# A change to a kernel

A Trainium2 kernel in Tile. Each change is traced through the code before it is run; then its result is given, and at the end why.

## The inputs

From the reference program:

~~~python
D_MODEL = 2048
BATCH = 1
SEQ = 256
DEPTH = 2
DEC_BATCH = 1
DEC_SEQ = 32
PAST_LEN = 128
CHUNK = 64
H_R = 8
DK = D_MODEL // 16
DV = D_MODEL // 8
QKW = H_R * DK
RV = H_R * DV
D_MLP = D_MODEL
G_MLP = 8
DG = D_MLP // G_MLP
GMLP_CHUNK = 128
ROPE_BASE = 10000.0
EPS = 1e-6
IN_SIZES = (QKW, QKW, RV, RV, D_MLP, D_MLP, D_MLP, D_MODEL, D_MODEL)
N_IN = QKW * 2 + RV * 2 + D_MLP * 3 + D_MODEL * 2
kernel_name = "retention_gmlp_gated_stream_step"
_drawn_inputs = setup_inputs
def setup_inputs(seed: int = 0) -> dict:
    key = jax.random.key(seed)
    ks = jax.random.split(key, 14)
    f32 = jnp.float32
    nrm = lambda k, shape, scale: jax.random.normal(k, shape, f32) * scale
    return {
        "x_prompt": nrm(ks[0], (BATCH, SEQ, D_MODEL), 1.0),
        "x_sample": nrm(ks[1], (DEC_BATCH, DEC_SEQ, D_MODEL), 1.0),
        "state_ret": nrm(ks[2], (DEPTH, DEC_BATCH, H_R, DK, DV), 0.5),
        "norm_g": 1.0 + nrm(ks[3], (DEPTH, D_MODEL), 0.02),
        "w_in": nrm(ks[4], (DEPTH, D_MODEL, N_IN), D_MODEL ** -0.5),
        "ws": nrm(ks[5], (DEPTH, G_MLP, GMLP_CHUNK, GMLP_CHUNK), GMLP_CHUNK ** -0.5),
        "ws_b": 1.0 + nrm(ks[6], (DEPTH, G_MLP, GMLP_CHUNK), 0.1),
        "ln_g": 1.0 + nrm(ks[7], (DEPTH, D_MLP), 0.02),
        "ln_b": nrm(ks[8], (DEPTH, D_MLP), 0.01),
        "w_ret_out": nrm(ks[9], (DEPTH, RV, D_MODEL), RV ** -0.5),
        "w_mlp_out": nrm(ks[10], (DEPTH, D_MLP, D_MODEL), D_MLP ** -0.5),
        "w_o": nrm(ks[11], (DEPTH, D_MODEL, D_MODEL), D_MODEL ** -0.5),
        "final_g": 1.0 + nrm(ks[12], (D_MODEL,), 0.02),
    }
def setup_inputs(seed=0):
    import zlib
    import numpy as np
    out = dict(_drawn_inputs(seed))
    spreads = {}
    factors = {'ln_g': 7.794, 'ln_b': 15.597, 'final_g': 8.454}
    for name, (base, spread) in spreads.items():
        noise = np.random.default_rng([zlib.crc32(name.encode()), seed]).standard_normal(out[name].shape)
        drawn = base * np.exp(spread * noise) if base else spread * noise
        out[name] = __import__('jax').numpy.asarray(drawn.astype(out[name].dtype))
    for name, factor in factors.items():
        out[name] = (out[name] * factor).astype(out[name].dtype)
    return out
~~~

## The kernel

This version passes the check below.

~~~python
from contextlib import ExitStack
import numpy as np
import concourse.bass as bass
import concourse.tile as tile
from concourse import mybir
from concourse._compat import with_exitstack
F32 = mybir.dt.float32
F32R = mybir.dt.float32r
I32 = mybir.dt.int32
AF = mybir.ActivationFunctionType
ALU = mybir.AluOpType
P = 128
DM = 2048
DEPTH = 2
TP = 256
TS = 32
T = TP + TS
PAST = 128
NK = DM // P
NPR = DM // 256
H = 8
DK = 128
EPS = 1e-6
BLK = (0, 128, 160)
TOK = ((0, 128), (1, 128), (2, 32))
Q0, K0, V0, GR0, U0, VM0, GM0, AR0, AM0 = 0, 4, 8, 16, 24, 32, 40, 48, 56
W_RET, W_MLP, W_O = 64, 72, 80
NPAIRS = 88
KP = 4
NPC = NK // KP
LOOK = 3
WARM = 10
RAW = 4
@with_exitstack
def trunk(ctx: ExitStack, tc: tile.TileContext, a, o):
    nc = tc.nc
    V, S, PE = nc.vector, nc.scalar, nc.tensor
    sb = ctx.enter_context(tc.tile_pool(name="sb", bufs=1))
    psw = ctx.enter_context(tc.tile_pool(name="psw", bufs=2, space=bass.MemoryType.PSUM))
    psx = ctx.enter_context(tc.tile_pool(name="psx", bufs=4, space=bass.MemoryType.PSUM))
    dr = ctx.enter_context(tc.tile_pool(name="dr", bufs=1, space=bass.MemoryType.DRAM))
    ctx.enter_context(tc.manual_schedule())
    def st(shape, tag, dt=F32, bufs=1):
        return sb.tile(shape, dt, tag=tag, name=tag, bufs=bufs)
    def aux():
        return psx.tile([P, 512], F32, tag="aux", name="aux")
    xs = dr.tile([P, NK, T], F32, name="xs", tag="xs")
    ident = st([P, P], "ident")
    ones = st([P, 4], "ones")
    cos = st([P, T], "cos")
    sin = st([P, T], "sin")
    kdec = st([P, H, 3], "kdec")
    qdec = st([P, H, TS], "qdec")
    ng = st([P, DEPTH, NK], "ng")
    fg = st([P, NK], "fg")
    zero = st([P, P], "wsr", bufs=2)
    qdh = [st([P, P], f"qdh{i}", F32R) for i in range(2)]
    qdl = [st([P, P], f"qdl{i}", F32R) for i in range(2)]
    w2s = [st([P, P], f"w2s{i}", F32R) for i in range(2)]
    mvl = st([P, 3, 2], "mvl")
    rst = st([P, 3], "rstok")
    def load(dst, src):
        nc.sync.dma_start(out=dst, in_=src)
    def rsqrt(src, n, tag):
        v = st([P, n], tag + "v", bufs=2)
        V.tensor_scalar(out=v, in0=src, scalar1=EPS, scalar2=None, op0=ALU.add)
        return newton(v, n, tag)
    def newton(v, n, tag, wide=None):
        y = st([P, n], tag + "y", bufs=2)
        t = st([P, n], tag + "t", bufs=2)
        V.tensor_scalar(out=t.bitcast(I32), in0=v.bitcast(I32), scalar1=1, scalar2=None,
                        op0=ALU.logical_shift_right)
        V.tensor_scalar(out=y.bitcast(I32), in0=t.bitcast(I32), scalar1=-1, scalar2=0x5F3759DF,
                        op0=ALU.mult, op1=ALU.add)
        for i in range(3):
            V.scalar_tensor_tensor(out=t, in0=y, scalar=-0.5, in1=y, op0=ALU.mult, op1=ALU.mult)
            V.tensor_tensor(out=t, in0=t, in1=v, op=ALU.mult)
            if i == 2 and wide is not None:
                shape = [P, n, wide.shape[2]]
                V.scalar_tensor_tensor(out=wide, in0=t.unsqueeze(2).to_broadcast(shape), scalar=1.5,
                                       in1=y.unsqueeze(2).to_broadcast(shape), op0=ALU.add, op1=ALU.mult)
                return wide
            V.scalar_tensor_tensor(out=y, in0=t, scalar=1.5, in1=y, op0=ALU.add, op1=ALU.mult)
        return y
    def to_hi(src, hi):
        S.copy(out=hi, in_=src)
    def to_lo(src, hi, lo):
        V.tensor_tensor(out=lo, in0=src, in1=hi.bitcast(F32), op=ALU.subtract)
    def mm3(out, lh, ll, rh, rl, start=True, stop=True):
        PE.matmul(out, lh, rh, start=start, stop=False)
        PE.matmul(out, lh, rl, start=False, stop=False)
        PE.matmul(out, ll, rh, start=False, stop=stop)
    HALF = slice(64, 128)
    ODD = (slice(32, 64), slice(96, 128))
    def fourfold(x):
        z4 = st([P, 2, P], "z4")
        S.copy(out=z4.rearrange("p j (r t) -> p j r t", r=4),
               in_=x[:, :, TP:T].unsqueeze(2).to_broadcast([P, 2, 4, TS]))
        return z4
    class Set:
        def __init__(self, phys):
            self.phys = phys
            self.hi, self.lo = [None] * NPR, [None] * NPR
        def alloc(self, c):
            self.hi[c] = st([P, 2, T], f"{self.phys}h{c}", F32R)
            self.lo[c] = st([P, 2, T], f"{self.phys}l{c}", F32R)
            return self.hi[c], self.lo[c]
    state = {}
    def prep_hi(hs, c, x, g):
        hi, lo = hs.alloc(c)
        for jj in range(2):
            kt = 2 * c + jj
            S.activation(out=hi[:, jj], in_=x[:, jj], func=AF.Copy, scale=g[:, kt:kt + 1])
    def prep_lo(hs, c, x, g):
        hi, lo = hs.hi[c], hs.lo[c]
        for jj in range(2):
            kt = 2 * c + jj
            V.scalar_tensor_tensor(out=lo[:, jj], in0=x[:, jj], scalar=g[:, kt:kt + 1],
                                   in1=hi[:, jj].bitcast(F32), op0=ALU.mult, op1=ALU.subtract)
    def add_sq(c, x):
        if c == 0:
            state["acc2"] = st([P, 2, T], "acc2")
            S.activation(out=state["acc2"], in_=x, func=AF.Square)
            yield
        else:
            sq = st([P, 2, T], "z", bufs=3)
            S.activation(out=sq, in_=x, func=AF.Square)
            yield
            V.tensor_tensor(out=state["acc2"], in0=state["acc2"], in1=sq, op=ALU.add)
    def rs_gen(last=None):
        acc = state["acc2"][:, 0]
        parts = [acc]
        if last is None:
            V.tensor_tensor(out=acc, in0=acc, in1=state["acc2"][:, 1], op=ALU.add)
            x4 = st([P, P], "wsr", bufs=2)
            V.tensor_copy(out=x4.rearrange("p (r t) -> p r t", r=4),
                          in_=acc[:, TP:T].unsqueeze(1).to_broadcast([P, 4, TS]))
            yield
            yield
        else:
            parts.append(last)
        p = aux()
        PE.matmul(p[:, 0:3], ident, ones[:, 1:4], start=True, stop=False)
        for n, x in enumerate(parts):
            for b in range(3):
                t = x4 if b == 2 and last is None else x[:, BLK[b]:BLK[b] + P]
                PE.matmul(p[:, b:b + 1], t, ones[:, 0:1],
                          start=False, stop=(n == len(parts) - 1 and b == 2))
        v = st([P, 3], "rsv")
        V.tensor_scalar(out=v, in0=p[:, 0:3], scalar1=1.0 / DM, scalar2=EPS, op0=ALU.mult, op1=ALU.add)
        yb = newton(v, 3, "rs", st([P, 3, P], "z", bufs=3))
        yield
        yield
        p = aux()
        PE.matmul(p[:, 0:128], yb[:, 0], ident, start=True, stop=True)
        PE.matmul(p[:, 128:256], yb[:, 1], ident, start=True, stop=True)
        PE.matmul(p[:, 256:288], yb[:, 2], ident[:, 96:128], start=True, stop=True)
        if last is not None:
            state["rs"] = p[:, 0:T]
        else:
            rs = st([P, T], "rsb")
            S.copy(out=rs, in_=p[:, 0:T])
            S.copy(out=rst, in_=yb[:, :, 0])
            yield
            state["rs"] = rs
            cr, sr = st([P, T], "cosr"), st([P, T], "sinr")
            V.tensor_tensor(out=cr, in0=cos, in1=rs, op=ALU.mult)
            V.tensor_tensor(out=sr, in0=sin, in1=rs, op=ALU.mult)
            state["cr"], state["sr"] = cr, sr
    def bc2(x):
        return x.unsqueeze(1).to_broadcast([P, 2, T])
    def scaled(ps, tag="z", bufs=3):
        z = st([P, 2, T], tag, bufs=bufs)
        V.tensor_tensor(out=z, in0=ps[:, :, 0:T], in1=bc2(state["rs"]), op=ALU.mult)
        return z
    def put_tokens(zt, src):
        V.transpose(out=zt[:, :, 0:8], in_=src[:, :, 0:TP].rearrange("p j (b t) -> p j b t", t=TS))
        V.transpose(out=zt[:, :, 8:12], in_=src[:, :, TP:T].unsqueeze(2).to_broadcast([P, 2, 4, TS]))
    def write_blocks(zt):
        zd = dr.tile([24, 32, 4, 32], F32, name="zd", tag="zd", bufs=3)
        for q in range(4):
            load(zd[:, :, q].rearrange("x t c -> t x c"), zt[32 * q:32 * q + 32])
        return zd
    def read_blocks(zd, dst):
        load(dst, zd.rearrange("(y b) t a c -> (b t) y (a c)", b=4))
    def write_tokens(zt):
        return write_blocks(zt.rearrange("p j b c -> p (j b) c"))
    def read_tokens(zd, dst):
        read_blocks(zd, dst.rearrange("p j b c -> p (j b) c"))
    def halves2(p):
        return p.rearrange("p (j c) -> p j c", j=2)
    def evac_vm(l, c, ps):
        if state.get("vml") != l:
            state["vml"] = l
            state["bst"] = st([P, 3, NPR, 6], "bst")
        bst = state["bst"]
        zt = st([P, 2, 12, TS], "zt")
        put_tokens(zt, ps)
        zd = write_tokens(zt)
        yield
        yield
        if c == 0:
            state["vmt"] = st([P, NPR, 2, 3, P], "vmacc")
        vmt = state["vmt"]
        read_tokens(zd, vmt[:, c])
        yield
        yield
        while "rs" not in state:
            yield
        for b in range(3):
            S.activation(out=vmt[:, c, :, b], in_=vmt[:, c, :, b], func=AF.Gelu, scale=rst[:, b:b + 1])
        yield
        for b in range(3):
            V.bn_stats(out=bst[:, b, c], in_=vmt[:, c, :, b])
        if c == NPR - 1:
            for b in range(3):
                V.bn_aggr(out=mvl[:, b], in_=bst[:, b].rearrange("p a s -> p (a s)"))
            state["ln"] = rsqrt(mvl[:, :, 1], 3, "ln")
    def load_sgu(l, g):
        if g == NPR:
            return
        lg, lb = st([P, 416], "c0", bufs=2)[:, 0:256], st([P, 256], "c1", bufs=2)
        load(lg, a["ln_g"][l, g].partition_broadcast(P))
        load(lb, a["ln_b"][l, g].partition_broadcast(P))
        bs = st([P, 384], "wh", bufs=2)[:, 0:T]
        load(bs, a["ws_b"][l, g].partition_broadcast(P))
        wr = st([P, P], "wsr", bufs=2)
        load(wr, a["ws"][l, g])
        wq = st([P, TS], "wsq", bufs=2)
        load(wq, a["ws_s"][l, g])
        state["sgu", g] = (lg, lb, bs, wr, wq)
    def sgu_gen(l, g):
        if g == 0:
            load_sgu(l, 0)
        lg, lb, bs, wr, wq = state.pop(("sgu", g))
        while "ln" not in state:
            yield
        if g == 0:
            yield
        vmt, r = state["vmt"], state["ln"]
        if g == NPR - 1:
            state.pop("ln")
        V.memset(wr[64:128, 0:64], 0.0)
        w2 = st([P, 2, P], "wsp", F32R)
        to_hi(wr, w2[:, 0])
        wsk = st([P, TS], "wsk", F32R, bufs=2)
        to_hi(wq, wsk)
        for b in range(3):
            x = vmt[:, g, :, b]
            V.scalar_tensor_tensor(out=x, in0=x, scalar=mvl[:, b, 0:1], in1=halves2(lg),
                                   op0=ALU.subtract, op1=ALU.mult)
            V.scalar_tensor_tensor(out=x, in0=x, scalar=r[:, b:b + 1], in1=halves2(lb),
                                   op0=ALU.mult, op1=ALU.add)
            if b == 0:
                yield
                to_lo(wr, w2[:, 0], w2[:, 1])
                for q in ODD:
                    to_lo(wq[q], wsk[q], wsk[q])
        yield
        vh, vl = st([P, 2, 3, P], "vh", F32R, bufs=2), st([P, 2, 2, P], "vl", F32R, bufs=2)
        to_hi(vmt[:, g], vh)
        load(halves2(o["gv"][l, :, g * 256:g * 256 + 256]), vmt[0:TS, g, :, 2])
        load_sgu(l, g + 1)
        yield
        to_lo(vmt[:, g, :, 0:2], vh[:, :, 0:2], vl)
        to_lo(vmt[HALF, g, :, 2], vh[HALF, :, 2], vh[HALF, :, 2])
        yield
        while ("u", g) not in state:
            yield
        sg = st([P, 2, T], "rqh")
        ps_ = aux()
        for d in range(2):
            p = aux().rearrange("p (b h i) -> p b h i", b=2, h=2)
            for b in range(2):
                PE.matmul(p[:, b], vh[:, d, b], w2, start=True, stop=False)
                PE.matmul(p[:, b, 0], vl[:, d, b], w2[:, 0], start=False, stop=True)
            PE.matmul(ps_[:, d * TS:d * TS + TS], vh[:, d, 2], wsk, start=True, stop=True)
            x = sg[:, d, 0:TP].rearrange("p (b i) -> p b i", b=2)
            V.tensor_tensor(out=x, in0=p[:, :, 1], in1=bs[:, 0:TP].rearrange("p (b i) -> p b i", b=2), op=ALU.add)
            V.tensor_tensor(out=x, in0=p[:, :, 0], in1=x, op=ALU.add)
        V.tensor_tensor(out=sg[:, :, TP:T], in0=ps_[:, 0:2 * TS].rearrange("p (d i) -> p d i", d=2),
                        in1=bs[:, TP:T].unsqueeze(1).to_broadcast([P, 2, TS]), op=ALU.add)
        V.tensor_tensor(out=sg, in0=sg, in1=state.pop(("u", g)), op=ALU.mult)
        state["s", g] = sg
    def evac_u(l, g, ps):
        z = scaled(ps, "zu", 2)
        S.activation(out=z, in_=z, func=AF.Gelu)
        yield
        state["u", g] = z
    def evac_gm(l, g, ps):
        z = scaled(ps)
        S.activation(out=z, in_=z, func=AF.Silu)
        yield
        while ("s", g) not in state:
            yield
        V.tensor_tensor(out=z, in0=z, in1=state.pop(("s", g)), op=ALU.mult)
        hi, lo = state["mg"].alloc(g)
        to_hi(z, hi)
        yield
        to_lo(z, hi, lo)
    def evac_am(l, c, ps):
        z = scaled(ps)
        S.activation(out=z, in_=z, func=AF.Sigmoid)
        state["sig", c] = z
        return
        yield
    SIG = (("rqh", 1), ("rql", 1), ("rkh", 1), ("rkl", 1), ("zu", 2), ("zu", 2), ("z", 3), ("z", 3))
    def evac_ar(l, c, ps):
        z = scaled(ps, *SIG[c])
        S.activation(out=z, in_=z, func=AF.Sigmoid)
        state["sig", c] = z
        return
        yield
    def evac_mlp(l, c, ps):
        if c == 0:
            t = st([P, 8 * 768], "vmacc")
            n = NPR * 2 * T
            state["acc"] = t[:, 0:n].rearrange("p (c j t) -> p c j t", c=NPR, j=2)
            state["rows"] = t[:, n:n + 1536].rearrange("p (n j b c) -> p n j b c", n=2, j=2, b=3)
        V.tensor_tensor(out=state["acc"][:, c], in0=ps[:, :, 0:T], in1=state.pop(("sig", c)), op=ALU.mult)
        return
        yield
    def rotary(ps, tag, key):
        cr, sr = state["cr"], state["sr"]
        r = st([P, 2, T], "zu", bufs=2)
        t = st([P, 2, T], "z", bufs=3)
        V.tensor_tensor(out=r, in0=ps[:, :, 0:T], in1=bc2(cr), op=ALU.mult)
        bh = [64, 2, T]
        V.tensor_tensor(out=t[0:64], in0=ps[64:128, :, 0:T],
                        in1=sr[64:128].unsqueeze(1).to_broadcast(bh), op=ALU.mult)
        yield
        V.tensor_tensor(out=t[64:128], in0=ps[0:64, :, 0:T],
                        in1=sr[0:64].unsqueeze(1).to_broadcast(bh), op=ALU.mult)
        V.tensor_tensor(out=r, in0=r, in1=t, op=ALU.add)
        hi, lo = st([P, 2, T], tag + "h", F32R), st([P, 2, T], tag + "l", F32R)
        to_hi(r, hi)
        yield
        to_lo(r, hi, lo)
        state[key] = r, hi, lo
    def pre_q(l, hp):
        for h in (2 * hp, 2 * hp + 1):
            d = st([P, 416], "c0", bufs=2)
            load(d, a["dmask"][h])
            state["d", h] = d
            s0 = st([P, 256], "c1", bufs=2)
            load(s0, a["s0"][l, h])
            state["s0", h] = s0
    def evac_q(l, hp, ps):
        yield from rotary(ps, "rq", "q")
    def evac_k(l, hp, ps):
        yield from rotary(ps, "rk", "k")
        r, rh, rl = state["k"]
        q, qh, ql = state["q"]
        r4 = fourfold(r)
        zt = st([P, 2, 12, TS], "zt")
        put_tokens(zt, r)
        zd = write_tokens(zt)
        yield
        kf = state["rows"][:, 0]
        for jj in range(2):
            h = 2 * hp + jj
            p, p2 = aux(), aux()
            j0, j1 = slice(0, 128), slice(128, 256)
            mm3(p[:, 0:256], rh[:, jj, j0], rl[:, jj, j0], qh[:, jj, 0:256], ql[:, jj, 0:256])
            mm3(p[:, 256:384], rh[:, jj, j1], rl[:, jj, j1], qh[:, jj, j1], ql[:, jj, j1])
            PE.matmul(p2[:, 0:TS], r4[:, jj], q[:, jj, TP:T], start=True, stop=True)
            d = state.pop(("d", h))
            w = st([P, 2 * T], "z", bufs=3)
            V.tensor_tensor(out=w[:, 0:384], in0=p[:, 0:384], in1=d[:, 0:384], op=ALU.mult)
            V.tensor_tensor(out=w[:, 384:416], in0=p2[:, 0:TS], in1=d[:, 384:416], op=ALU.mult)
            V.tensor_tensor(out=w[:, 416:448], in0=q[:, jj, TP:T], in1=qdec[:, h], op=ALU.mult)
            wh, wl = st([P, 384], "wh", F32R, bufs=2), st([P, 384], "wl", F32R, bufs=2)
            w2 = w2s[jj][:, 0:TS]
            parts = ((w[:, 0:384], wh, wl), (w[:, 416:448], qdh[jj][:, 0:TS], qdl[jj][:, 0:TS]),
                     (w[HALF, 384:416], w2[HALF], w2[HALF]))
            for src, hi, lo in parts[:2]:
                to_hi(src, hi)
            to_hi(w[:, 384:416], w2)
            yield
            for src, hi, lo in parts:
                to_lo(src, hi, lo)
            state["w", h] = (wh, wl)
            if jj == 0:
                read_tokens(zd, kf)
        yield
        kh, kl = st([P, 2, 3, P], "kdh", F32R), st([P, 2, 2, P], "kdl", F32R)
        for jj in range(2):
            for b in range(3):
                dc = kdec[:, 2 * hp + jj, b:b + 1]
                S.activation(out=kh[:, jj, b], in_=kf[:, jj, b], func=AF.Copy, scale=dc)
        for jj in range(2):
            for b in range(3):
                q = HALF if b == 2 else slice(0, P)
                V.scalar_tensor_tensor(out=kl[:, jj, b] if b < 2 else kh[q, jj, b], in0=kf[q, jj, b],
                                       scalar=kdec[q, 2 * hp + jj, b:b + 1],
                                       in1=kh[q, jj, b].bitcast(F32), op0=ALU.mult, op1=ALU.subtract)
        state["kd"] = (kh, kl)
    def evac_v(l, h, ps):
        jj = h % 2
        zt = st([P, 2, 12, TS], "zt")
        put_tokens(zt, ps)
        s0 = state.pop(("s0", h))
        s0h, s0l = st([P, 256], "s0h", F32R), st([P, 256], "s0l", F32R)
        to_hi(s0, s0h)
        zd = write_tokens(zt)
        yield
        to_lo(s0, s0h, s0l)
        yield
        vf = state["rows"][:, 1 - jj]
        read_tokens(zd, vf)
        yield
        yield
        vh, vl = st([P, 2, 3, P], "vh", F32R, bufs=2), st([P, 2, 2, P], "vl", F32R, bufs=2)
        for b in range(3):
            S.activation(out=vh[:, :, b], in_=vf[:, :, b], func=AF.Copy, scale=rst[:, b:b + 1])
        yield
        for b in range(2):
            V.scalar_tensor_tensor(out=vl[:, :, b], in0=vf[:, :, b], scalar=rst[:, b:b + 1],
                                   in1=vh[:, :, b].bitcast(F32), op0=ALU.mult, op1=ALU.subtract)
        for q in ODD:
            V.scalar_tensor_tensor(out=vh[q, :, 2], in0=vf[q, :, 2], scalar=rst[q, 2:3],
                                   in1=vh[q, :, 2].bitcast(F32), op0=ALU.mult, op1=ALU.subtract)
        yield
        while ("w", h) not in state or "kd" not in state:
            yield
        wh, wl = state.pop(("w", h))
        kh, kl = state["kd"]
        if jj:
            state.pop("kd")
        po, pq = aux(), aux()
        v0, v1, u0, u1 = vh[:, :, 0], vh[:, :, 1], vl[:, :, 0], vl[:, :, 1]
        pa, pb, pc = halves2(po[:, 0:256]), halves2(po[:, 256:512]), pq[:, 0:256]
        mm3(pa, wh[:, 0:128], wl[:, 0:128], v0, u0)
        mm3(pb, wh[:, 128:256], wl[:, 128:256], v0, u0, stop=False)
        mm3(pb, wh[:, 256:384], wl[:, 256:384], v1, u1, start=False)
        PE.matmul(halves2(pc), w2s[jj], vh[:, :, 2], start=True, stop=False)
        mm3(pc, qdh[jj], qdl[jj], s0h, s0l, start=False)
        bst = st([P, 3, 6], "gst", bufs=2)
        mv = st([P, 3, 2], "mvg", bufs=2)
        src = (po[:, 0:256], po[:, 256:512], pq[:, 0:256])
        for b in range(3):
            V.bn_stats(out=bst[:, b], in_=src[b])
        for b in range(3):
            V.bn_aggr(out=mv[:, b], in_=bst[:, b])
        y = rsqrt(mv[:, :, 1], 3, "gn")
        nb = st([P, 3], "gnb", bufs=2)
        V.scalar_tensor_tensor(out=nb, in0=mv[:, :, 0], scalar=-1.0, in1=y, op0=ALU.mult, op1=ALU.mult)
        yield
        on = st([P, 3, 256], "on")
        for b in range(3):
            S.activation(out=on[:, b], in_=src[b], func=AF.Identity, bias=nb[:, b:b + 1], scale=y[:, b:b + 1])
        p = aux()
        mm3(halves2(p[:, 0:256]), kh[:, jj, 0], kl[:, jj, 0], v0, u0, stop=False)
        mm3(halves2(p[:, 0:256]), kh[:, jj, 1], kl[:, jj, 1], v1, u1, start=False)
        PE.matmul(halves2(p[:, 256:512]), kh[:, jj, 2], vh[:, :, 2], start=True, stop=True)
        so = st([P, 2, 256], "so")
        S.copy(out=so[:, 0], in_=p[:, 0:256])
        V.scalar_tensor_tensor(out=so[:, 1], in0=s0, scalar=float(GAMMA[h] ** TS), in1=p[:, 256:512],
                               op0=ALU.mult, op1=ALU.add)
        yield
        load(o["sp"][l, h], so[:, 0])
        load(o["ss"][l, h], so[:, 1])
        zt = st([P, 24, TS], "zt")
        V.transpose(out=zt, in_=on.rearrange("p b (f t) -> p (b f) t", t=TS))
        zd = write_blocks(zt)
        yield
        yield
        zr = state["rows"][:, 1 - jj].rearrange("p j b c -> p (j b) c")
        read_blocks(zd, zr)
        yield
        yield
        state["on", h] = zr.rearrange("p (b j) t -> p j b t", b=3)
    def evac_gr(l, h, ps):
        z = scaled(ps)
        S.activation(out=z, in_=z, func=AF.Silu)
        yield
        while ("on", h) not in state:
            yield
        on = state.pop(("on", h))
        x = z[:, :, 0:TP].rearrange("p j (b t) -> p j b t", b=2)
        V.tensor_tensor(out=x, in0=x, in1=on[:, :, 0:2], op=ALU.mult)
        V.tensor_tensor(out=z[:, :, TP:T], in0=z[:, :, TP:T], in1=on[:, :, 2, 0:TS], op=ALU.mult)
        hi, lo = state["rg"].alloc(h)
        to_hi(z, hi)
        yield
        to_lo(z, hi, lo)
    def evac_ret(l, c, ps):
        z = state.pop(("sig", c))
        V.tensor_tensor(out=z, in0=ps[:, :, 0:T], in1=z, op=ALU.mult)
        V.tensor_tensor(out=z, in0=z, in1=state["acc"][:, c], op=ALU.add)
        hi, lo = state["mr"].alloc(c)
        to_hi(z, hi)
        yield
        to_lo(z, hi, lo)
    def load_x(l, c):
        if c < NPR:
            x = st([P, 2, T], "zu", bufs=2)
            load(x, (a["x"] if l == 0 else xs)[:, 2 * c:2 * c + 2])
            state["x", c] = x
    def pre_o(l, c):
        if c == 0:
            load_x(l, 0)
            load_x(l, 1)
    def evac_o(l, c, ps):
        x = state.pop(("x", c))
        V.tensor_tensor(out=x, in0=ps[:, :, 0:T], in1=x, op=ALU.add)
        if l + 1 < DEPTH:
            hs = state["h"]
            prep_hi(hs, c, x, ng[:, l + 1])
            sq = add_sq(c, x)
            next(sq)
            yield
            prep_lo(hs, c, x, ng[:, l + 1])
            run(sq)
            load(xs[:, 2 * c:2 * c + 2], x)
            if c == NPR - 1:
                state.pop("rs")
                start(rs_gen())
        else:
            if c == 0:
                state["yg"] = st([P, NPR, 2, T], "vmacc")
            scale_out(c, x, 0)
            scale_out(c, x, 1)
            sq = add_sq(c, x)
            next(sq)
            yield
            run(sq)
        load_x(l, c + 2)
    def run(gen):
        for _ in gen:
            pass
    def scale_out(c, x, jj):
        kt = 2 * c + jj
        S.activation(out=state["yg"][:, c, jj], in_=x[:, jj], func=AF.Copy, scale=fg[:, kt:kt + 1])
    def evac_last(jj, c, p):
        x, acc2 = state["x", c], state["acc2"]
        V.tensor_tensor(out=x[:, jj], in0=p, in1=x[:, jj], op=ALU.add)
        sq = st([P, 2, T], "z", bufs=3)[:, 0]
        V.tensor_tensor(out=sq, in0=x[:, jj], in1=x[:, jj], op=ALU.mult)
        if jj == 0:
            V.tensor_tensor(out=acc2[:, 0], in0=acc2[:, 0], in1=acc2[:, 1], op=ALU.add)
            V.tensor_tensor(out=acc2[:, 0], in0=acc2[:, 0], in1=sq, op=ALU.add)
        scale_out(c, x, jj)
        return sq
    jobs = []
    sets = {}
    for l in range(DEPTH):
        A, B = ("A", "B") if l % 2 == 0 else ("B", "A")
        hs, mg, rg, mr = Set(A), Set(B), Set(B), Set(A)
        sets[l] = (hs, mg, rg, mr)
        def job(pair, ops, fn, c, pre=None, l=l):
            jobs.append((l, pair, ops, fn, c, pre))
        for c in range(NPR):
            job(VM0 + c, hs, evac_vm, c)
        for g in range(NPR):
            job(U0 + g, hs, evac_u, g, lambda l, g: start(sgu_gen(l, g)))
            job(GM0 + g, hs, evac_gm, g)
        job(AM0, hs, evac_am, 0)
        for c in range(NPR):
            if c + 1 < NPR:
                job(AM0 + c + 1, hs, evac_am, c + 1)
            job(W_MLP + c, mg, evac_mlp, c)
        for hp in range(H // 2):
            job(Q0 + hp, hs, evac_q, hp, pre_q)
            job(K0 + hp, hs, evac_k, hp)
            for jj in range(2):
                job(V0 + 2 * hp + jj, hs, evac_v, 2 * hp + jj)
            for jj in range(2):
                job(GR0 + 2 * hp + jj, hs, evac_gr, 2 * hp + jj)
        for c in range(NPR):
            job(AR0 + c, hs, evac_ar, c)
        for c in range(NPR):
            job(W_RET + c, rg, evac_ret, c)
        for c in range(NPR):
            job(W_O + c, mr, evac_o, c, pre_o)
    pieces = [(j, i) for j in range(2, len(jobs)) for i in range(NPC)]
    pieces = [(0, 0), (1, 0), (0, 1), (0, 2), (1, 1), (0, 3), (1, 2), (1, 3)] + pieces
    raws, halves = {}, {}
    def emit_raw(s):
        if s >= len(pieces):
            return
        j, i = pieces[s]
        l, pair = jobs[j][0], jobs[j][1]
        r = st([P, KP, 256], "raw", bufs=RAW)
        n = KP if s else KP // 2
        for k in range(0, KP, n):
            yield
            load(r[:, k:k + n], wsrc(l, pair)[:, i * KP + k:i * KP + k + n])
        raws[s] = r
    def wsrc(l, pair):
        if pair < 64:
            return a["w_in"][l, pair]
        return a[("w_ret", "w_mlp", "w_o")[(pair - 64) // 8]][l, (pair - 64) % 8]
    def emit_hi(s):
        if s >= len(pieces):
            return
        h = st([P, KP, 256], "whi", F32R, bufs=LOOK + 2)
        to_hi(raws[s], h)
        halves[s] = (h, None)
    def emit_lo(s):
        if s >= len(pieces):
            return
        r, h = raws.pop(s), halves[s][0]
        lo = st([P, KP, 256], "wlo", F32R, bufs=LOOK + 1)
        to_lo(r, h, lo)
        halves[s] = (h, lo)
    active = []
    def start(gen):
        active.append(gen)
    def tick():
        for g in list(active):
            try:
                next(g)
            except StopIteration:
                active.remove(g)
    x0 = st([P, NPR, 2, T], "vmacc")
    hs0 = sets[0][0]
    def load0(c):
        load(x0[:, c], a["x"][:, 2 * c:2 * c + 2])
    def prep0(c):
        prep_hi(hs0, c, x0[:, c], ng[:, 0])
        prep_lo(hs0, c, x0[:, c], ng[:, 0])
    V.memset(zero, 0.0)
    V.memset(ones, 0.0)
    V.memset(ones[:, 0:1], 1.0)
    V.memset(mvl, 1.0)
    S.copy(out=fg[:, 0:1], in_=ones[:, 0:1])
    warm = aux()
    for _ in range(WARM):
        PE.matmul(warm[:, 0:P], zero, zero, start=True, stop=True)
    load(ng, a["norm_g"])
    load0(0)
    first = emit_raw(0)
    next(first)
    next(first)
    load0(1)
    run(first)
    run(emit_raw(1))
    load0(2)
    load0(3)
    run(emit_raw(2))
    load0(4)
    load0(5)
    run(emit_raw(3))
    for q in qdh + qdl:
        S.copy(out=q, in_=zero)
    for q in w2s:
        S.copy(out=q, in_=zero)
    prep0(0)
    h0 = st([P, KP, 256], "whi", F32R, bufs=LOOK + 2)
    l0 = st([P, KP, 256], "wlo", F32R, bufs=LOOK + 1)
    r0 = raws.pop(0)
    for k in range(0, KP, KP // 2):
        ks = slice(k, k + KP // 2)
        if k:
            prep0(1)
        to_hi(r0[:, ks], h0[:, ks])
        to_lo(r0[:, ks], h0[:, ks], l0[:, ks])
    halves[0] = h0, l0
    emit_hi(1)
    emit_lo(1)
    prep0(2)
    prep0(3)
    emit_hi(2)
    emit_lo(2)
    prep0(4)
    prep0(5)
    run(emit_raw(4))
    load0(6)
    load0(7)
    run(emit_raw(5))
    for n, t in (("ident", ident), ("cos", cos), ("sin", sin), ("kdec", kdec), ("qdec", qdec),
                 ("final_g", fg)):
        load(t, a[n])
    emit_hi(3)
    run(emit_raw(6))
    tiles = {}
    last = len(jobs) - 1
    for s, (j, i) in enumerate(pieces):
        l, pair, ops, fn, c, pre = jobs[j]
        emit_hi(s + LOOK + 1)
        emit_lo(s + LOOK)
        run(emit_raw(s + LOOK + RAW))
        if s == 1:
            prep0(6)
            prep0(7)
        if i == 0:
            if j == last:
                tiles[j] = [aux(), aux()]
            else:
                ps = psw.tile([P, 2, 512], F32, tag="ps", name="ps")
                tiles[j] = [ps[:, 0], ps[:, 1], ps]
            hs, mg, rg, mr = sets[l]
            state["mg"], state["rg"], state["mr"] = mg, rg, mr
            if l + 1 < DEPTH:
                state["h"] = sets[l + 1][0]
            if pre is not None:
                pre(l, c)
        po = tiles[j]
        h, lo = halves.pop(s)
        def mm(k, jj):
            kt = i * KP + k
            xh, xl = ops.hi[kt // 2][:, kt % 2], ops.lo[kt // 2][:, kt % 2]
            cs = slice(jj * 128, jj * 128 + 128)
            mm3(po[jj][:, 0:T], h[:, k, cs], lo[:, k, cs], xh, xl,
                start=(kt == 0), stop=(kt == NK - 1))
        if j == last and i == NPC - 1:
            for jj in range(2):
                for k in range(KP):
                    mm(k, jj)
                last_sq = evac_last(jj, c, po[jj][:, 0:T])
        else:
            for k in range(KP):
                for jj in range(2):
                    mm(k, jj)
            if i == NPC - 1:
                start(fn(l, c, po[2]))
        tick()
        if 1 <= s < 5:
            for cc in (2 * s - 2, 2 * s - 1):
                start(add_sq(cc, x0[:, cc]))
        if s == 5:
            start(rs_gen())
    while active:
        tick()
    run(rs_gen(last_sq))
    yg, rs = state["yg"], state["rs"]
    for jj in range(2):
        V.tensor_tensor(out=yg[:, 0, jj], in0=rs, in1=yg[:, 0, jj], op=ALU.mult)
        load(o["y"][:, jj], yg[:, 0, jj])
    for c in range(1, NPR):
        V.tensor_tensor(out=yg[:, c], in0=bc2(rs), in1=yg[:, c], op=ALU.mult)
        load(o["y"][:, 2 * c:2 * c + 2], yg[:, c])
GAMMA = [1.0 - 2.0 ** (-5.0 - h) for h in range(H)]
def _consts():
    f = np.float32
    half = DK // 2
    inv = f(1) / np.power(f(10000), np.arange(half, dtype=f) / f(half))
    pos = np.concatenate([np.arange(TP), PAST + np.arange(TS)]).astype(f)
    ang = (inv[:, None] * pos[None, :]).astype(np.float64)
    c, s = np.cos(ang).astype(f), np.sin(ang).astype(f)
    g = np.array(GAMMA, dtype=np.float64)
    i = np.arange(TP)
    sc = DK ** -0.5
    jb, ib = np.arange(P)[:, None], i[None, :]
    causal = (ib // 64) >= (jb // 64)
    d = np.where(causal[None], g[:, None, None] ** np.abs(ib - jb)[None], 0.0) * sc
    kd = np.zeros((P, H, 3))
    p = np.arange(P)[:, None]
    for b in range(2):
        kd[:, :, b] = g[None, :] ** (TP - 1 - (p + b * P)) * sc
    kd[:, :, 2] = g[None, :] ** (TS - 1 - p % TS) * sc
    d = np.concatenate([d, d[:, :, :P], np.tile(d[:, :TS, :TS], (1, P // TS, 1))], -1)
    qd = g[None, :, None] ** (np.arange(TS)[None, None, :] + 1.0)
    return {
        "cos": np.concatenate([c, c], 0),
        "sin": np.concatenate([s, -s], 0),
        "dmask": d.astype(f),
        "kdec": kd.astype(f),
        "qdec": np.ascontiguousarray(np.broadcast_to(qd, (P, H, TS))).astype(f),
        "ident": np.eye(P, dtype=f),
    }
def kernel(**inputs):
    import concourse.bacc as _bacc
    from concourse.bass_utils import run_bass_kernel_spmd as _run
    x = {k: np.asarray(v) for k, v in inputs.items()}
    cc = np.ascontiguousarray
    def pmajor(v):
        return cc(np.moveaxis(v.reshape(v.shape[:-1] + (NK, P)), -1, 0))
    def wlay(w):
        n = w.shape[-1] // 256
        return cc(w.reshape(DEPTH, NK, P, n, 256).transpose(0, 3, 2, 1, 4))
    xt = np.concatenate([x["x_prompt"][0], x["x_sample"][0]], 0).T.reshape(NK, P, T)
    wsb = x["ws_b"]
    arrays = {
        "x": cc(xt.transpose(1, 0, 2)),
        "w_in": wlay(x["w_in"]),
        "w_ret": wlay(x["w_ret_out"]),
        "w_mlp": wlay(x["w_mlp_out"]),
        "w_o": wlay(x["w_o"]),
        "norm_g": pmajor(x["norm_g"]),
        "final_g": pmajor(x["final_g"]),
        "ws": cc(x["ws"].transpose(0, 1, 3, 2)),
        "ws_s": cc(np.tile(x["ws"].transpose(0, 1, 3, 2)[:, :, :TS, :TS], (1, 1, P // TS, 1))),
        "ws_b": cc(np.concatenate([wsb, wsb, wsb[:, :, :TS]], -1)),
        "ln_g": cc(x["ln_g"].reshape(DEPTH, NPR, 256)),
        "ln_b": cc(x["ln_b"].reshape(DEPTH, NPR, 256)),
        "s0": cc(x["state_ret"][:, 0]),
    }
    arrays.update(_consts())
    outs = {
        "y": (P, NK, T),
        "sp": (DEPTH, H, DK, 256),
        "ss": (DEPTH, H, DK, 256),
        "gv": (DEPTH, TS, DM),
    }
    nc = _bacc.Bacc("TRN2", target_bir_lowering=False, num_devices=1, dynamic_dma_scratch_size=1024)
    a, o = {}, {}
    for n, v in arrays.items():
        a[n] = nc.dram_tensor(f"in_{n}", v.shape, mybir.dt.from_np(v.dtype), kind="ExternalInput").ap()
    for n, shape in outs.items():
        o[n] = nc.dram_tensor(f"out_{n}", shape, F32, kind="ExternalOutput").ap()
    with tile.TileContext(nc) as tc:
        trunk(tc, a, o)
    r = _run(nc, [{f"in_{n}": v for n, v in arrays.items()}], core_ids=[0]).results[0]
    y = r["out_y"].transpose(2, 1, 0).reshape(T, DM)
    return (
        cc(y[None, :TP]),
        cc(y[None, TP:]),
        r["out_sp"][:, None],
        r["out_ss"][:, None],
        r["out_gv"][:, None],
    )
~~~

## The check

Each version is built for the chip and then run in the instruction-level simulator with its race detector on. The run must end, and the outputs must be finite and agree with the reference within bounds. A version can fail by a data race, a semaphore race, a deadlock, NaN or inf, wrong values, a read of memory that it has not written, or a refusal by the build. The simulator fills memory that was never written with NaN and refuses most reads of bytes that still belong to an earlier tile. Tile gives a tile its slot at its first write; tiles of one tag take their slots in the order in which the code first writes them, while other ready work may be reordered; a deadlock over slots is found when the kernel is built.

## Change 1, to the kernel above

~~~diff
--- before.py
+++ after.py
@@ -205,6 +205,7 @@
         read_tokens(zd, vmt[:, c])
         yield
         yield
+        yield
         while "rs" not in state:
             yield
         for b in range(3):
@@ -383,6 +384,7 @@
             if jj == 0:
                 read_tokens(zd, kf)
         yield
+        yield
         kh, kl = st([P, 2, 3, P], "kdh", F32R), st([P, 2, 2, P], "kdl", F32R)
         for jj in range(2):
             for b in range(3):
@@ -408,6 +410,7 @@
         yield
         vf = state["rows"][:, 1 - jj]
         read_tokens(zd, vf)
+        yield
         yield
         yield
         vh, vl = st([P, 2, 3, P], "vh", F32R, bufs=2), st([P, 2, 2, P], "vl", F32R, bufs=2)
@@ -467,6 +470,7 @@
         yield
         zr = state["rows"][:, 1 - jj].rearrange("p j b c -> p (j b) c")
         read_blocks(zd, zr)
+        yield
         yield
         yield
         state["on", h] = zr.rearrange("p (b j) t -> p j b t", b=3)
~~~

### Trace

1. The diff adds only `yield`s; no buffer, bank, tag, shape or index changes.
- `evac_vm`: one yield after `read_tokens(zd, vmt[:, c])`, so Gelu and `bn_stats` come a tick later (vmacc, bst, "ln").
- `evac_k`: one yield before the `kdh`/`kdl` writes.
- `evac_v`, first: one yield after `read_tokens(zd, vf)`, so `vh`, `vl`, the matmuls and `so` move.
- `evac_v`, second: one yield after `read_blocks(zd, zr)`, so `state["on", h]` comes later.

2. Clock. Each job has NPC=4 pieces, each ending in one `tick()`. `start(fn(...))` precedes the last piece's tick, and `active` runs oldest first. `tc.manual_schedule()` wraps the kernel, so each engine is taken to receive its instructions in emission order.

3. Hunk 1. Let VM7 end at tick 0. It reads at 2, runs Gelu at 5 and sets "ln" at 6. `sgu_gen(l,0)` spends 6 on its `g == 0` yield, writes `w2` at 7, and reaches `load_sgu(l, g + 1)` at 9. U1 begins at iteration 9, and `sgu_gen(l,1)` pops `("sgu", 1)` in tick 9. Is the key there? sgu0 is older and runs first, so yes.
`wsp` has one slot: sgu1 writes it on ScalarE at 9, while sgu0's matmuls read it at 11. Those need `vh` (ScalarE, 9, ahead of sgu1's write) and `vl` (VectorE, 10, ahead of sgu1's `to_lo`). Nothing they need stands behind the blocked write, so this closes.

4. Hunk 2. Let K end at 0. `kf` is read into `rows[:, 0]` at 4, and the `kd` tiles are written at 7 instead of 6. V1 overwrites `rows[:, 0]` at 10. V0 needs `kd` at 11. This closes.

5. Hunk 3, data. V0 ends at 4, V1 at 8, GR0 at 12, GR1 at 16; the next Q begins at 17. V1 now runs `vh` 13, `vl` 14, matmuls 15, and `so` (last read of `s0`) at 16. `pre_q` reloads "c1" at iteration 17, after that read. `wh`, `w2s` and `qdh` are rewritten only at 27 onward. These close.

6. Hunk 3, single-slot tags. `s0h`, `s0l = st([P, 256], "s0h", F32R), st([P, 256], "s0l", F32R)` use bufs=1. V0 writes `s0h` at 4 and reads it in `mm3(pc, qdh[jj], qdl[jj], s0h, s0l, start=False)`. V1 executes `to_hi(s0, s0h)` on ScalarE at tick 8. Does V1's write stand before something V0 still needs?
Old code: V0's `vh` at 8, emitted before V1's `to_hi` because V0 is older; `vl` at 9, before V1's `s0l` write; matmuls at 10. ScalarE stalls on the slot, but TensorE and VectorE can finish V0's part. Main pieces through 10 already have `whi` and `wlo` through LOOK, so the stall resolves.
New code: V0 reads `vf` at 6, idles at 7 and 8, and issues `S.activation(out=vh[:, :, b], ...)` at 9. V1's `to_hi` at 8 is now ahead of it on ScalarE. The Trainium skill states that ScalarE's queue is strict FIFO.

7. Following the cycle: V1's `to_hi` needs the `s0h` slot; the slot needs V0's `mm3(pc, ...)` at 11; TensorE also has `mm3(pa, ..., v0, u0)` ahead of it, which needs `vh`; `vh` is behind V1's `to_hi`. Can V0's matmul get `vh` elsewhere? No: those activations are its only writers. Can another slot serve? `st` defaults to bufs=1. The ring closes in the first hp of layer 0, independent of engine timing.

8. Hunk 4. V0 sets "on" at 18 and V1 at 22; GR0 and GR1 consume them in those ticks. `rows[:, 0]` is next written at 28, `rows[:, 1]` at 30. The "z" sequence is GR0 12–19, GR1 16–23, Q 20–21, K from 24: three slots suffice. `zd` has at most two live of three. `evac_gr` polls in Python and emits nothing meanwhile. This closes.

9. Weighing: values, ranges and rotating buffers hold under the delays. The `s0h` ring of step 7 holds on every schedule that keeps ScalarE's emission order. It would dissolve only if the builder moved V0's ready `vh` activation ahead of V1's waiting write, which `manual_schedule` makes unlikely. A slot deadlock, reported at build, is forecast.

Verdict before the run: it deadlocks (chance of passing: 13 in 100).

### Result

The version deadlocked.

~~~text
DeadlockException: Deadlock detected!
Tile s0h_6357 (needed by I-6359, InstTensorCopy from kernel.py::86) is waiting for a slot of tag 's0h' (without tag= or offset=, a tile's tag is its name) of pool 'sb' (bufs=1); all of that tag's slots are held by s0h_6206.
Tile raw_6406 (needed by I-6407, InstDMACopy from kernel.py::63) is waiting for a slot of tag 'raw' (without tag= or offset=, a tile's tag is its name) of pool 'sb' (bufs=4); all of that tag's slots are held by raw_6253, raw_6284, raw_6328, raw_6369.
If the tiles on a line above must be live at the same time, raise bufs= for their tag or give some of them another tag.
  line 807, in kernel: with tile.TileContext(nc) as tc:
~~~

## Trying a fix

Steps 6 and 7 found it: s0h_6357, wanted by I-6359 (V1's `to_hi`), waits for s0h_6206, V0's tile; the raw line follows behind. V1's conversion must be emitted after V0's `vh` and `vl`; moving it keeps every added `yield` and the single slot.

~~~diff
--- before.py
+++ after.py
@@ -403,15 +403,15 @@
         put_tokens(zt, ps)
         s0 = state.pop(("s0", h))
+        zd = write_tokens(zt)
+        yield
+        yield
+        vf = state["rows"][:, 1 - jj]
+        read_tokens(zd, vf)
+        yield
+        yield
+        yield
         s0h, s0l = st([P, 256], "s0h", F32R), st([P, 256], "s0l", F32R)
         to_hi(s0, s0h)
-        zd = write_tokens(zt)
-        yield
         to_lo(s0, s0h, s0l)
-        yield
-        vf = state["rows"][:, 1 - jj]
-        read_tokens(zd, vf)
-        yield
-        yield
-        yield
         vh, vl = st([P, 2, 3, P], "vh", F32R, bufs=2), st([P, 2, 2, P], "vl", F32R, bufs=2)
         for b in range(3):
~~~

V0 now writes `s0h` and `s0l` at tick 9 and emits their last reads at 11; V1 first writes them at 13, so everything V0 needs is already ahead on each queue. `s0` stays live until `so` as before, with V1's last read at 16 and the "c1" reload at 17. No space is added. The remaining risk is a second ring hidden behind the first, such as `wsp` or "z"; the recounted ticks leave room for both. Chance of passing: 90 in 100.

The patched version passed the check.

The pass confirms that moving the two conversions past the three yields that follow `read_tokens(zd, vf)` removes the slot deadlock, and that no second ring stops the build; the patched version was not run on a chip. The patch cures the fault: all four added yields and the single slots of `s0h` and `s0l` stay. It gives up converting `s0` while the `zd` round trip is under way.

## Why change 1 failed

The rule: under a manual schedule, with one slot per tag, a younger generator's write must not be emitted ahead of a same-engine instruction that the older holder still needs to finish with that slot. It comes from the slot count in `st` and from in-order issue on ScalarE; that `tc.manual_schedule()` keeps emission order is an assumption which the deadlock agrees with. Before the change both instructions fell in tick 8, and V0, older in `active`, emitted its `vh` first.

On a chip. The build stops while the instructions are being ordered, so no program exists and nothing reaches a chip.

The trace in hindsight. Steps 6 and 7 decided it, and by the real cause. One clause of step 7 is too wide: the activations are not the only writers of `vh`, since `V.scalar_tensor_tensor(out=vh[q, :, 2], ...)` rewrites part of its third block on VectorE. That instruction reads the activations' output, and `v0` has no other writer, so the ring stands.

Steps 2 and 9 rest on a guess, that `tc.manual_schedule()` keeps emission order on each engine; the printed code does not define it, and the deadlock agrees with it. The patched version keeps all the added yields, so its pass supports the conclusions of steps 3, 4 and 8 together, though no run tested a hunk alone. The trace did not foresee the `raw` line, a likely consequence of the stalled ScalarE. Step 6 compares the `s0l` write with `vl` only for the old code. In the changed code V1's `to_lo(s0, s0h, s0l)` falls in tick 9 and V0's `vl` in tick 10, so by the same count VectorE has a like ring over `s0l`, which is why `to_lo` had to move as well.

To carry over. When a yield is added to interleaved generators under a manual schedule, recount, for each tag whose slots can all be held at once, whether the write that waits for a slot is now emitted ahead of a same-engine instruction that a holder needs to finish with its slot. Tags with a single buffer have the least room.
